# A change to a kernel

A Trainium2 kernel in raw Bass. Each change is traced through the code before it is run; then its result is given, and at the end why.

## The inputs

From the reference program:

~~~python
D_MODEL = 1024
BATCH = 1
SEQ = 256
DEPTH = 1
HG_HEADS = 8
HG_DK = 128
HG_DV = 128
HG_WIDTH = HG_HEADS * HG_DK
HG_VWIDTH = HG_HEADS * HG_DV
HG_CHUNK = 64
NSA_HEADS = 16
NSA_KV = 4
NSA_GROUP = NSA_HEADS // NSA_KV
NSA_DH = 64
NSA_WIDTH = NSA_HEADS * NSA_DH
NSA_KVW = NSA_KV * NSA_DH
CMP_LEN = 32
CMP_STRIDE = 16
CMP_HIDDEN = 256
SEL_BLOCK = 64
SEL_TOPK = 16
WINDOW = 512
Q_BLOCK = 64
ROPE_THETA = 500000.0
ROPE_DIM = NSA_DH // 4
D_FF = 4 * D_MODEL
PLE_DIM = 256
EPS = 1e-6
NEG = -1e30
IN_SIZES = [HG_WIDTH, HG_WIDTH, HG_VWIDTH, HG_VWIDTH,
            NSA_WIDTH, 6 * NSA_KVW, 3 * NSA_HEADS,
            D_MODEL, D_MODEL]
N_IN = int(sum(IN_SIZES))
SPLIT_POINTS = [int(v) for v in np.cumsum(IN_SIZES)[:-1]]
HEAD_DIM = 64
MOBA_HEADS = 8
MOBA_BLOCK = 256
MOBA_TOPK = 3
DSA_HEADS = 8
DSA_MAX_TOPK = 256
IDX_HEADS = 8
IDX_DIM = 64
N_GROUPS = 4
EXPERTS_PER_GROUP = 8
N_EXPERTS = N_GROUPS * EXPERTS_PER_GROUP
EXPERT_TOPK = 2
EXPERT_FF = 512
Q_CHUNK = 128
def setup_inputs(seed=0):
    out = dict(first_inputs(seed))
    for name, value in second_inputs(seed + 1).items():
        if name != "x":
            out[name + "_2"] = value
    return out
def setup_inputs(seed=0):
    import zlib
    import numpy as np
    out = dict(_drawn_inputs(seed))
    spreads = {}
    factors = {'cmp_pe_k': 6.751,
     'g_mix_2': 5.526,
     'g_ffn_2': 2.842,
     'b_group_2': 7.408,
     'b_expert_2': 8.0,
     'g_final_2': 2.839}
    for name, (base, spread) in spreads.items():
        noise = np.random.default_rng([zlib.crc32(name.encode()), seed]).standard_normal(out[name].shape)
        drawn = base * np.exp(spread * noise) if base else spread * noise
        out[name] = jnp.asarray(drawn.astype(out[name].dtype))
    for name, factor in factors.items():
        out[name] = (out[name] * factor).astype(out[name].dtype)
    return out
~~~

## The kernel

This version passes the check below. Parts that the changes do not touch are left out, as marked.

~~~python
import math
from contextlib import ExitStack
import numpy as np
import concourse.bass as bass
from concourse import mybir
TAPS = False
F32 = mybir.dt.float32
I32 = mybir.dt.int32
U32 = mybir.dt.uint32
ALU = mybir.AluOpType
ACT = mybir.ActivationFunctionType
AX = mybir.AxisListType
T = 256
# ... lines 14 to 42 left out
class Queue:
    def __init__(self, sem):
        self.sem, self.n, self.items, self.reached = sem, 0, [], {}
    def wait(self, *tokens):
# ... lines 47 to 52 left out
    def op(self, fn, *tokens):
        self.wait(*tokens)
        self.n += 1
        self.items.append((fn, self.sem))
        return self.now()
    def group(self, fns, *tokens):
        self.wait(*tokens)
        for fn in fns[:-1]:
            self.items.append((fn, None))
        return self.op(fns[-1])
    def dma(self, out, in_, sem, total, *tokens):
        self.wait(*tokens)
        self.items.append((lambda e: e.dma_start(out, in_), (sem, 16)))
        return (sem, total)
    def now(self):
        return (self.sem, self.n) if self.n else None
    def part(self):
        self.saved, self.before, self.items, self.ways = (self.n, dict(self.reached)), self.items, [], []
# ... lines 71 to 85 left out
    def emit(self, eng, items):
        for fn, s in items:
            if fn is None:
                eng.wait_ge(s[0], s[1])
# ... lines 90 to 95 left out
def build(nc, A, out):
    ctx = ExitStack()
    with ctx:
        def sb(name, cols, dt=F32, parts=128):
            return ctx.enter_context(nc.sbuf_tensor(name, [parts, cols], dt))
        def sem(name):
            return ctx.enter_context(nc.semaphore(name))
        ring = [sb(f"ring{i}", 4096) for i in range(NR)]
        AR = sb("arena", 14 * 2048)
        def U(i, n=1, off=0):
            return AR[:, i * 2048 + off:i * 2048 + off + int(n * 2048)]
        misc, carved = sb("misc", 4192), {"n": 0}
        def carve(n):
            carved["n"] += n
            return misc[:, carved["n"] - n:carved["n"]]
        cst = sb("cst", C_N)
        PS = [ctx.enter_context(nc.psum_tensor(f"ps{i}", [128, 1024], F32)) for i in range(4)]
# ... lines 113 to 119 stand in the diff
        s_col0 = sem("s_col0")
        pe, act, dve, pool, sp = Queue(s_pe), Queue(s_act), Queue(s_dve), Queue(s_pool), Queue(None)
        ident = cst[:, C_ID:C_ID + 128]
        X = U(0).rearrange("p (m n) -> p m n", m=2)
        cols = sb("cols", 32)
        lbrow = sb("lbrow", 128, parts=16)
# ... lines 126 to 129 left out
        rowb = [carve(1024), sb("rowb1", 1024)]
# ... lines 131 to 139 left out
        def slab(src, a, slot=None):
            k = slot
            if slot is None:
                k = order[at_slab["n"] % len(order)]
                at_slab["n"] += 1
            loads[k] += 1
            n = src.shape[-1]
            tok = sp.dma(ring[k][:, 0:n], src, s_slab[k], 16 * loads[k], slab_users[k])
            return ring[k][:, 0:n].rearrange("p (a n) -> p a n", a=a), tok, k
        def done(k, tok):
            slab_users[k] = tok
        w_in, w_in2 = A["w_in"], A["w_in_2"]
        def late_loads():
            sp.dma(lbrow[:, :], A["hg_lb_logits"].rearrange("a (h p) -> (a h) p", p=128), s_rows, 0)
            sp.dma(gnb[:, :], A["hg_gnorm"][0].partition_broadcast(128), s_rows, 0)
            for i, n in enumerate(("cmp_pe_k", "cmp_pe_v")):
                sp.dma(peb[:, i * 16:i * 16 + 16], A[n + "_t"], s_rows, 0)
            sp.dma(smallw[:, 0:384], A["w_in_gate"], s_rows, 0)
            for i, n in enumerate(("cmp_wk2", "cmp_wv2")):
# ... lines 159 to 165 stand in the diff
            return (s_rows, 16 * 12)
        unit_users = [None] * 4
        at = {"unit": 0}
        kept = set()
        def unit():
            while at["unit"] % 4 in kept:
                at["unit"] += 1
            i = at["unit"] % 4
            at["unit"] += 1
            return PS[i], i
        def mm(out_, l, r, s, e, skip=False):
            return lambda q: q.matmul(out_, l, r, start=s, stop=e, skip_group_check=skip)
        def tr(out_, in_, k=128):
            return lambda q: q.transpose(out_, in_, cst[0:k, C_ID:C_ID + k])
        tapsem = sem("tap")
        taps = []
        def tap(name, ap, *tokens):
            if TAPS:
                taps.append(name)
                o = nc.dram_tensor("tap_" + name, list(ap.shape), F32, kind="ExternalOutput").ap()
                sp.dma(o, ap, tapsem, 0, *tokens)
                for q_ in (pe, act, dve, pool):
                    q_.wait((tapsem, 16 * len(taps)))
        st = sb("stats", 64)
        def rsqrt(v, y, t, tok):
            tok = dve.op(lambda q: q.tensor_scalar(y.bitcast(I32), v.bitcast(I32), -0.5, 1597463007.0, ALU.mult, ALU.add), tok)
            tok = dve.op(lambda q: q.tensor_scalar(v, v, -0.5, None, ALU.mult), tok)
            for _ in range(3):
                tok = dve.op(lambda q: q.tensor_tensor(t, y, y, ALU.mult), tok)
                tok = dve.op(lambda q: q.tensor_tensor(t, t, v, ALU.mult), tok)
                tok = dve.op(lambda q: q.scalar_tensor_tensor(y, t, 1.5, y, ALU.add, ALU.mult), tok)
# ... lines 197 to 200 left out
        def rsqrt1(v, y, t, tok):
            tok = dve.op(lambda q: q.tensor_scalar(y.bitcast(I32), v.bitcast(I32), -0.5, 1597463007.0, ALU.mult, ALU.add), tok)
            tok = dve.op(lambda q: q.tensor_scalar(v, v, -0.5, None, ALU.mult), tok)
            for _ in range(3):
                tok = dve.op(lambda q: q.scalar_tensor_tensor(t, y, v, y, ALU.mult, ALU.mult), tok)
                tok = dve.op(lambda q: q.scalar_tensor_tensor(y, t, 1.5, y, ALU.add, ALU.mult), tok)
            return tok
        def row_scale(src, r0, tokens):
            out_ = []
            for m in range(2):
                tok = act.op(lambda q, m=m: q.activation(junk[:, :], src[:, m, :], ACT.Square, accum_out=column(m)),
                             tokens[m], act.now(), dve.now() if m == 0 else None)
# ... lines 213 to 238 stand in the diff
                n = len(part)
                for j, (cs, P, t) in enumerate(part):
                    w = cs.stop - cs.start
                    ta = act.op(lambda q, P=P, j=j, w=w, m=m: q.activation(junk[:, 0:w], P, ACT.Square, accum_out=column(6 + 2 * m + j)),
                                t, act.now(), dve.now() if (m, j) == (0, 0) else None)
                v, y, x = column(6 + 2 * m), column(m), column(4 + m)
                t = ta
                if n == 2:
                    t = dve.op(lambda q, v=v, m=m: q.tensor_tensor(v, v, column(7 + 2 * m), ALU.add), t)
                if rs is not None:
                    r2 = column(10 + m)
                    t = dve.op(lambda q, r2=r2, m=m: q.tensor_tensor(r2, column(rs + m), column(rs + m), ALU.mult), t)
                    t = dve.op(lambda q, r2=r2, v=v: q.tensor_scalar(v, v, r2, 1.0 / D, ALU.mult, ALU.mult), t)
                    t = dve.op(lambda q, r2=r2, v=v: q.tensor_scalar(v, v, r2, EPS, ALU.mult, ALU.add), t)
                else:
                    t = dve.op(lambda q, v=v: q.tensor_scalar(v, v, 1.0 / D, EPS, ALU.mult, ALU.add), t)
                t = rsqrt1(v, y, x, t)
                if rs is not None:
                    t = dve.op(lambda q, y=y, r2=r2: q.tensor_tensor(y, y, r2, ALU.mult), t)
                res = []
                for cs, P, _ in part:
                    a = dve.op(lambda q, P=P, cs=cs, y=y, m=m: q.scalar_tensor_tensor(dst[:, m, cs], P, y, row[:, cs], ALU.mult, ALU.mult), t, t_row)
                    h = (cs.start + cs.stop) // 2
# ... lines 262 to 275 stand in the diff
            return unit_users[i]
        def project_t(W, tok_w, k, rhs, toks, evac):
            P, i = unit()
            fns = []
            for j in range(4):
                for c in range(8):
                    fns.append(mm(P[:, j * 256:j * 256 + 256], W[:, c, j * 128:j * 128 + 128], rhs[:, c, :], c == 0, c == 7))
            t = pe.group(fns, tok_w, toks, unit_users[i])
# ... lines 284 to 289 stand in the diff
                if m == 0:
                    held["s"] = slab(src, nk)
                W, tw, k = held["s"]
                P, i = unit()
                t = pe.group([mm(P[:, 0:512], lhs[:, c, m * 128:m * 128 + 128], W[:, c, :], c == 0, c == nk - 1) for c in range(nk)],
                             tw, toks, unit_users[i])
                if m:
                    done(k, t)
                unit_users[i] = evac(P[:, 0:512], m, t)
            return [lambda: step(0), lambda: step(1)]
        def gate_steps(src, Gd, r, got, guard):
            steps = []
            for i in range(2):
                def ev(P, m, t, i=i):
                    a = act.op(lambda q: q.activation(Gd[:, m, i * 512:i * 512 + 512], P, ACT.Sigmoid, scale=column(r + m)), t, guard)
                    got[m].append(a)
                    return a
                steps += halves(src(i), XT, 8, t_u, ev)
            return steps
        def weigh_steps(src, lhs, nk, toks, Gd, got, into=None, total=None):
            steps = []
            for i in range(2):
                def ev(P, m, t, i=i):
                    g = Gd[:, m, i * 512:i * 512 + 512]
                    a = dve.op(lambda q: q.tensor_tensor(g, P, g, ALU.mult), t, got[m])
                    if into is None:
                        total[m].append(a)
                    else:
                        o = into[:, m, i * 512:i * 512 + 512]
                        total[m].append(pool.op(lambda q: q.tensor_tensor(o, o, g, ALU.add), a, total[m]))
# ... lines 320 to 339 stand in the diff
                kept.discard(x)
        def scaled_to(dst, r, toks_list, *more):
            def f(P, t):
                out_ = []
                for m in range(2):
                    p, d, c = P[:, m * 512:m * 512 + 512], dst[:, m, :], column(r + m)
                    if m:
                        out_.append(act.op(lambda q, p=p, d=d, c=c: q.activation(d, p, ACT.Copy, scale=c), t, list(more)))
                    else:
                        out_.append(dve.op(lambda q, p=p, d=d, c=c: q.tensor_scalar(d, p, c, None, ALU.mult), t, list(more)))
# ... lines 350 to 352 left out
        def pm(P):
            return P[:, :].rearrange("p (m n) -> p m n", m=2)
        XT = U(1).rearrange("p (c t) -> p c t", c=8)
# ... lines 356 to 360 left out
        SC1, SC1Q, SC2, SC3, SC4 = 32, 34, 36, 38, 40
        t_u = turn(X, XT, cols[:, 0:8], [[t_x0, t_id], [t_x1, t_id]], t_col0)
        t_rs = row_scale(X, SC1, [t_x0, t_x1])
# ... lines 364 to 414 left out
        t_small = late_loads()
# ... lines 416 to 418 left out
        P, i = unit()
# ... lines 420 to 422 left out
        unit_users[i] = t
# ... lines 424 to 446 left out
        t1 = dve.op(lambda q: q.tensor_copy(rr[:, :].unsqueeze(2), Lc[:, :, 15:16]), tB)
# ... lines 448 to 450 left out
        t2 = dve.op(lambda q: q.tensor_tensor(g3[:, :, 0:7], r3[:, :, 1:8], r3[:, :, 0:7], ALU.subtract), t1)
        t2 = dve.op(lambda q: q.tensor_tensor(g3[:, :, 0:7], g3[:, :, 0:7], last, ALU.add), t2)
# ... lines 453 to 461 left out
        V = U(6).rearrange("p (m n) -> p m n", m=2)
# ... lines 463 to 506 left out
            def ev(P, m, t):
                d, c = dst[:, m, :], column(r + m)
                if m:
                    a = act.op(lambda q: q.activation(d, P, ACT.Copy, scale=c), t, list(more))
                else:
                    a = dve.op(lambda q: q.tensor_scalar(d, P, c, None, ALU.mult), t, list(more))
                toks.append(a)
                return a
# ... lines 515 to 596 left out
        GA = U(7).rearrange("p (m n) -> p m n", m=2)
        GB = U(6).rearrange("p (m n) -> p m n", m=2)
        ga_t, gb_t, mg_t = [[], []], [[], []], [[], []]
# ... lines 600 to 615 left out
        qt_toks = [heads_t(lambda j, m=m: NQ[:, m, j * 128:j * 128 + 128], QT, 8, m, nq_toks, hg_over) for m in range(2)]
# ... lines 617 to 624 left out
        for n, (off, dst) in {"kc": (0, KCT), "vc": (256, VCT), "ks": (512, KST), "kw": (1024, KWT)}.items():
# ... lines 626 to 653 left out
        P, i = unit()
# ... lines 655 to 658 left out
        unit_users[i] = t_gt
# ... lines 660 to 668 left out
        for j, (n, src, wn) in enumerate((("kc", KCT, "cmp_wk1"), ("vc", VCT, "cmp_wv1"))):
# ... lines 670 to 682 left out
        P, i = unit()
        t = pe.group([mm(P[64 * j:64 * j + 60, 0:256], FL[j][:, l * 60:l * 60 + 60], cw[j][0][:, l, :], l == 0, l == 15)
                      for l in range(16) for j in range(2)], cw[0][1], cw[1][1], flat, unit_users[i])
        for _, _, k in cw:
# ... lines 687 to 689 left out
        unit_users[i] = t_hr
        fillers += gate_steps(lambda i: w_in[15 + i], GB, SC1, gb_t, [flat, t_yat])
        fill(1)
        P, i = unit()
# ... lines 694 to 700 left out
        P, i = unit()
# ... lines 702 to 714 left out
        fns = []
# ... lines 716 to 720 left out
        tv = pe.group(fns, tr4)
# ... lines 722 to 728 left out
        unit_users[i] = t_vcm[-1]
# ... lines 730 to 850 left out
        ob_tok = {0: [cmp_t[0]], 1: [cmp_t[1]]}
        csel = sb("csel", 16)
        def fin_nsa(branch):
            def f(m, heads, P, su, t):
                H = len(heads)
# ... lines 856 to 869 left out
        for br, KTT, voff, kn in ((1, KST, 768, "ks"), (2, KWT, 1280, "kw")):
            for m in range(2):
                for h0 in range(0, 16, 8 // (m + 1)):
                    hs = list(range(h0, h0 + 8 // (m + 1)))
                    jobs.append(attention(
                        m, hs, qr_of,
                        lambda h, nk, KTT=KTT: KTT[64 * (h % 2):64 * (h % 2) + 64, h // 4, 0:nk],
                        lambda h, kt, voff=voff: KV[:, kt, voff + (h // 4) * 64:voff + (h // 4) * 64 + 64],
                        cmask[:, 128:256] if m == 0 else cmask[:, 0:256], PT1, fin_nsa(br),
                        qrt_toks, qt_toks, kd[kn], t_cm, kv_toks, cmp_t))
        pipeline(jobs, 2)
# ... lines 881 to 958 stand in the diff
                a = act.op(lambda q, P=P, m=m, cs=cs: q.activation(GB[:, m, cs], P, ACT.Sigmoid), t)
                a = dve.op(lambda q, m=m, cs=cs: q.tensor_tensor(MG[:, m, cs], EP[:, m, cs], GB[:, m, cs], ALU.mult), a, t_ep, t_h2)
                res.append((cs, MG[:, m, cs], a))
# ... lines 962 to 970 stand in the diff
                a = cst[:, x + m * 32:x + m * 32 + 32]
                t_tab = dve.op(lambda q, a=a, m=m: q.tensor_scalar(a, a, column(SC3 + m), None, ALU.mult), t_rs)
        names = ("qi", "qa", "ka", "qb", "kb", "va", "vb")
        place = {"qa": 0, "ka": 1, "va": 2, "qb": 3, "kb": 4, "vb": 5, "qi": 6}
        dstT = {"qa": U(2, 0.5), "ka": U(2, 0.5, 1024), "qb": U(3, 0.5), "kb": U(3, 0.5, 1024), "qi": U(4, 0.5)}
        dstV = {"va": U(5, 0.5), "vb": U(5, 0.5, 1024)}
        STG = [U(9, 0.5), U(9, 0.5, 1024)]
# ... lines 978 to 982 left out
        def rope_full(dst, P3, nh, *tokens):
# ... lines 984 to 993 left out
            b2 = pool.op(lambda q: q.tensor_tensor(d4[:, :, :, 32:64], tt[2], tt[3], ALU.add))
            rt_free[0] = b2
            return a, b2
        def turn4(n, S, b2):
            T4 = dstT[n].rearrange("p (c t) -> p c t", c=4)
            P2, i2 = unit()
            fns = [tr(P2[:, (m * 4 + c) * 128:(m * 4 + c) * 128 + 128], S[:, m, c * 128:c * 128 + 128]) for m in range(2) for c in range(4)]
            t2 = pe.group(fns, b2, unit_users[i2])
            r = []
            for m in range(2):
                pv = P2[:, m * 512:m * 512 + 512].rearrange("p (c t) -> p c t", c=4)
                sc = 0.125 if n in ("qa", "qb") else 1.0
                r.append(act.op(lambda q, m=m, pv=pv: q.activation(T4[:, :, m * 128:m * 128 + 128], pv, ACT.Copy, scale=sc), t2, t_u))
            unit_users[i2] = r[-1]
            return r, t2
        ki = sb("ki", 256)
# ... lines 1010 to 1019 stand in the diff
        a, b2 = rope_full(ki3[:, :, 0:64], pm(P)[:, :, 0:64], 1, t)
        unit_users[i] = a
# ... lines 1022 to 1028 stand in the diff
                tV[n] = tl
            else:
                b = nst % 2
                nst += 1
                S = STG[b].rearrange("p (m n) -> p m n", m=2)
                hold = {}
                def ev(P, t, S=S, b=b, hold=hold):
# ... lines 1036 to 1042 stand in the diff
                tT[n2], t2 = turn4(n2, S2_, b2)
                stg_free[bb] = t2
            if j == 2:
                t_row3 = sp.dma(rowb[1][:, :], A["g_final_2"].partition_broadcast(128), s_late, 16, t_h2)
            if j == 1:
                KIT = U(4, 0.125, 1024)
                P, i = unit()
                t = pe.group([tr(P[:, m * 128:m * 128 + 128], ki3[:, m, :]) for m in range(2)], b3, unit_users[i])
                t_ki = act.op(lambda q, P=P: q.activation(KIT, P[:, 0:256], ACT.Copy), t, t_u)
# ... lines 1052 to 1060 left out
        GA2 = U(11).rearrange("p (m n) -> p m n", m=2)
        GB2 = U(10).rearrange("p (m n) -> p m n", m=2)
        ga_t, gb_t, mg_t = [[], []], [[], []], [[], []]
        fillers += gate_steps(lambda i: w_in2[7 + i], GA2, SC3, ga_t, t_u)
        for m in range(2):
            nk = 128 * (m + 1)
# ... lines 1067 to 1069 left out
            RLV = RL[:, 0:8 * nk].rearrange("p (h s) -> p h s", h=8)
            t = None
            for h0 in range(0, 8, 8 // (m + 1)):
                H = 8 // (m + 1)
# ... lines 1074 to 1077 left out
                for par in range(2):
                    pv = P[:, par * 512:par * 512 + 512].rearrange("p (h s) -> p h s", h=H // 2)
# ... lines 1080 to 1101 left out
        def fin2(w):
            def f(m, heads, P, su, t):
                H = len(heads)
# ... lines 1105 to 1141 left out
        M2T = U(12).rearrange("p (c t) -> p c t", c=8)
        for step in (weigh_steps(lambda i: A["w_proj_a_2"][i], OT[0], 4, ot, GA2, ga_t, None, mg_t)
                     + weigh_steps(lambda i: A["w_proj_b_2"][i], OT[1], 4, ot, GB2, gb_t, GA2, mg_t)):
# ... lines 1145 to 1163 left out
        wide = lambda n, e, x=None: slab(A[n][e], 8, x)
        deep = lambda e, x=None: slab(A["w2_2"][e], 8, x)
        deep_half = lambda e, n: slab(A["w2_2"][e][:, n * 2048:n * 2048 + 2048], 4)
        early = {}
        def take(n, e, x=None):
            early[(n, e)] = deep(e, x) if n == "w2_2" else wide(n, e, x)
        slab_users[NR + 4] = t_ot
        take("w3_2", 3, NR + 4)
# ... lines 1172 to 1187 stand in the diff
            if x is not None:
                slab_users[x] = pe_out
            take(n[:2] + "_2", e, x)
        order[:] = [early[x][2] for x in (("w1_2", 0), ("w3_2", 0), ("w1_2", 1), ("w3_2", 1), ("w1_2", 2), ("w3_2", 2), ("w2_2", 0), ("w2_2", 1), ("w1_2", 3), ("w3_2", 3))]
        at_slab["n"] = 0
        rw = routw[:, :].rearrange("p (c n) -> p c n", c=8)
        P, i = unit()
        t = pe.group([mm(P[:, m * 512:m * 512 + 36], XT[:, c, m * 128:m * 128 + 128], rw[:, c, :], c == 0, c == 7)
                      for m in range(2) for c in range(8)], t_t, t_small, unit_users[i])
# ... lines 1197 to 1203 left out
        unit_users[i] = t
# ... lines 1205 to 1220 left out
        P, i = unit()
# ... lines 1222 to 1228 left out
        unit_users[i] = t
# ... lines 1230 to 1243 left out
        def final(Y, tokens):
# ... lines 1245 to 1248 left out
            sp.wait((s_out, 32))
# ... lines 1250 to 1254 left out
        def fours():
# ... lines 1256 to 1296 left out
            def up(k):
                b = k % 2
                out_ = []
                for n in ("w1_2", "w3_2"):
                    W = [early.get((n, e)) or wide(n, e) for e in range(4 * k, 4 * k + 4)]
# ... lines 1302 to 1321 left out
            def down(k):
                b = k % 2
                es = range(4 * k, 4 * k + 4)
                if k < NG - 1:
                    W = [early.get(("w2_2", e)) or deep(e) for e in es]
                    W = [[(w[:, 4 * n:4 * n + 4, :], tw, x) for w, tw, x in W] for n in range(2)]
                else:
                    W = [[deep_half(e, n) for e in es] for n in range(2)]
# ... lines 1330 to 1508 left out
        t_t = turn(M2, XT, cols[:, 24:32], t)
# ... lines 1510 to 1551 left out
        if taps:
            sp.wait((tapsem, 16 * len(taps)))
# ... lines 1554 to 1580 left out
        k, width = w.shape
# ... lines 1582 to 1612 left out
~~~

## The check

Each version is built for the chip and then run in the instruction-level simulator with its race detector on. The run must end, and the outputs must be finite and agree with the reference within bounds. A version can fail by a data race, a semaphore race, a deadlock, NaN or inf, wrong values, a read of memory that it has not written, or a refusal by the build. The simulator fills memory that was never written with NaN and refuses most reads of bytes that still belong to an earlier tile.

## Change 1, to the kernel above

~~~diff
--- before.py
+++ after.py
@@ -113,7 +113,7 @@
         s_pe, s_act, s_dve, s_pool = sem("s_pe"), sem("s_act"), sem("s_dve"), sem("s_pool")
         s_slab = [sem(f"s_slab{i}") for i in range(NR + 5)]
         s_c, s_x, s_rows, s_w, s_out = (sem(n) for n in ("s_c", "s_x", "s_rows", "s_w", "s_out"))
-        s_row2 = sem("s_row2")
+        s_row1, s_row2, s_idx = sem("s_row1"), sem("s_row2"), sem("s_idx")
         s_late = sem("s_late")
         s_x1 = sem("s_x1")
         s_id = sem("s_id")
@@ -159,7 +159,7 @@
                 sp.dma(wk2[:, i * 128:i * 128 + 128].rearrange("p (c n) -> p c n", c=2),
                        A[n][0].rearrange("(c p) n -> p c n", p=128), s_rows, 0)
             sp.dma(rowb[0][:, :], A["norm_post_mix"][0].partition_broadcast(128), s_rows, 0)
-            sp.dma(rowb[1][:, :], A["norm_post_mlp"][0].partition_broadcast(128), s_rows, 0)
+            sp.dma(rowb[1][:, 0:512].rearrange("p (m n) -> p m n", m=2), A["p"][0, 0].rearrange("(m p) n -> p m n", p=128), s_rows, 0)
             sp.dma(routw[:, :], A["w_route"], s_rows, 0)
             sp.dma(routb[:, 0:4], A["b_group_2"][0].partition_broadcast(128), s_rows, 0)
             sp.dma(routb[:, 4:36], A["b_expert_2"][0].partition_broadcast(128), s_rows, 0)
@@ -213,26 +213,25 @@
                 tok = dve.op(lambda q, m=m: q.tensor_scalar(column(m), column(m), 1.0 / D, EPS, ALU.mult, ALU.add), tok)
                 out_.append(rsqrt1(column(m), column(r0 + m), column(4 + m), tok))
             return out_
+        def turn_half(src, dst, scale, m, *tokens):
+            P, i = unit()
+            t = pe.group([tr(P[:, c * 128:c * 128 + 128], src[:, m, c * 128:c * 128 + 128]) for c in range(8)],
+                         list(tokens), unit_users[i])
+            o = dst[:, :, m * 128:m * 128 + 128]
+            pv = P[:, :].rearrange("p (c t) -> p c t", c=8)
+            if scale is None:
+                if m:
+                    r = act.op(lambda q: q.activation(o, pv, ACT.Copy), t)
+                else:
+                    r = dve.op(lambda q: q.tensor_copy(o, pv), t)
+            else:
+                b = scale.unsqueeze(2).broadcast_to([128, 8, 128])
+                r = dve.op(lambda q: q.tensor_tensor(o, pv, b, ALU.mult), t)
+            unit_users[i] = r
+            return r
         def turn(src, dst, scale, tokens, also=None):
-            toks = []
-            for m in range(2):
-                P, i = unit()
-                t = pe.group([tr(P[:, c * 128:c * 128 + 128], src[:, m, c * 128:c * 128 + 128]) for c in range(8)],
-                             tokens[m], also, unit_users[i])
-                o = dst[:, :, m * 128:m * 128 + 128]
-                pv = P[:, :].rearrange("p (c t) -> p c t", c=8)
-                if scale is None:
-                    if m:
-                        r = act.op(lambda q, o=o, pv=pv: q.activation(o, pv, ACT.Copy), t)
-                    else:
-                        r = dve.op(lambda q, o=o, pv=pv: q.tensor_copy(o, pv), t)
-                else:
-                    b = scale.unsqueeze(2).broadcast_to([128, 8, 128])
-                    r = dve.op(lambda q, o=o, pv=pv, b=b: q.tensor_tensor(o, pv, b, ALU.mult), t)
-                unit_users[i] = r
-                toks.append(r)
-            return toks
-        def norm_add(parts, dst, row, t_row, rs=None):
+            return [turn_half(src, dst, scale, m, tokens[m], also) for m in range(2)]
+        def norm_add(parts, dst, row, t_row, rs=None, each=None):
             out_ = []
             for m in range(2):
                 part = parts(m)
@@ -262,14 +261,14 @@
                     for eng, c2 in ((pool, slice(cs.start, h)), (dve, slice(h, cs.stop))):
                         res.append(eng.op(lambda q, c2=c2, m=m: q.tensor_tensor(X[:, m, c2], X[:, m, c2], dst[:, m, c2], ALU.add), a))
                 out_.append(res)
+                if each is not None:
+                    each(m, res)
             return out_
         def project(W, tok_w, k, lhs, nk, toks, evac, width=512):
             P, i = unit()
-            fns = []
             for m in range(2):
-                for c in range(nk):
-                    fns.append(mm(P[:, m * 512:m * 512 + width], lhs[:, c, m * 128:m * 128 + 128], W[:, c, :], c == 0, c == nk - 1))
-            t = pe.group(fns, tok_w, toks, unit_users[i])
+                t = pe.group([mm(P[:, m * 512:m * 512 + width], lhs[:, c, m * 128:m * 128 + 128], W[:, c, :], c == 0, c == nk - 1)
+                              for c in range(nk)], tok_w, toks[m], unit_users[i])
             if k is not None:
                 done(k, t)
             unit_users[i] = evac(P, t)
@@ -284,6 +283,87 @@
             done(k, t)
             unit_users[i] = evac(P, t)
             return unit_users[i]
+        def quarters(A):
+            n = A.shape[1] // 2
+            return A[:, 0:n, 0:128], A[:, n:2 * n, 0:128], A[:, 0:n, 128:256], A[:, n:2 * n, 128:256]
+        def token_sums(eng, A, S, tok0, tok1, free):
+            A11, A12, A21, A22 = quarters(A)
+            S1, S2, S3, S4 = S
+            out_ = {1: (A11, tok0), 2: (A12, tok0), 4: (A22, tok1)}
+            def sums(tok1=tok1):
+                t1 = eng.op(lambda q: q.tensor_tensor(S1, A21, A22, ALU.add), tok1, tok0, free)
+                t2 = eng.op(lambda q: q.tensor_tensor(S2, S1, A11, ALU.subtract), t1)
+                t3 = eng.op(lambda q: q.tensor_tensor(S3, A11, A21, ALU.subtract))
+                t4 = eng.op(lambda q: q.tensor_tensor(S4, A12, S2, ALU.subtract), t2)
+                out_.update({3: (S4, t4), 4: (A22, tok1), 5: (S1, t1), 6: (S2, t2), 7: (S3, t3)})
+            return out_, sums
+        def weight_sums(B11, B12, B21, B22, T, loaded, free):
+            T1, T2, T4 = T
+            tok = {n: loaded for n in (1, 2, 3)}
+            def first():
+                tok[5] = dve.op(lambda q: q.tensor_tensor(T1, B12, B11, ALU.subtract), loaded, free.get(5))
+            def second():
+                tok[6] = dve.op(lambda q: q.tensor_tensor(T2, B22, T1, ALU.subtract), tok[5], free.get(6))
+            def third():
+                tok[7] = dve.op(lambda q: q.tensor_tensor(B12, B22, B12, ALU.subtract), tok[5])
+            def fourth():
+                tok[4] = dve.op(lambda q: q.tensor_tensor(T4, B21, T2, ALU.subtract), tok[6], free.get(4))
+            return {1: B11, 2: B21, 3: B22, 4: T4, 5: T1, 6: T2, 7: B12}, tok, [first, second, third, fourth]
+        def product(out_, a, b, start, turned):
+            n = a.shape[1]
+            if turned:
+                return [mm(out_[:, j * 128:j * 128 + 128], b[:, c, j * 128:j * 128 + 128], a[:, c, :], start and c == 0 and j == 0, c == n - 1, True)
+                        for j in range(4) for c in range(n)]
+            return [mm(out_, a[:, c, :], b[:, c, :], start and c == 0, c == n - 1, True) for c in range(n)]
+        def pair_job(ws, T, free):
+            (W0_, t0, k0), (W1_, t1, k1) = ws
+            B, tok, ops = weight_sums(W0_[:, 0:4], W1_[:, 0:4], W0_[:, 4:8], W1_[:, 4:8], T, [t0, t1], free)
+            return {"B": B, "tok": tok, "ops": ops, "k": (k0, k1), "free": free}
+        def seven(job, S, tmp, tmp_free, turned, put, nxt, between=None):
+            B, tok = job["B"], job["tok"]
+            (PB, ib), (PA, ia) = unit(), unit()
+            kept.add(ia)
+            kept.add(ib)
+            O, Y, Z, V = PA[:, 0:512], PA[:, 512:1024], PB[:, 0:512], PB[:, 512:1024]
+            x, z, v, u = tmp
+            free = nxt["free"] if nxt else {}
+            def go(n, out_, start, *tokens):
+                a, ta = S[n]
+                return pe.group(product(out_, a, B[n], start, turned), ta, tok[n], list(tokens))
+            def ahead(n):
+                if nxt:
+                    nxt["ops"][n]()
+            t1 = go(1, O, True, unit_users[ia])
+            tx = act.op(lambda q: q.activation(x, O, ACT.Copy), t1, tmp_free)
+            t2 = go(2, Y, True)
+            done(job["k"][0], t2)
+            c11 = put(0, 0, lambda o: dve.op(lambda q: q.tensor_tensor(o, Y, x, ALU.add), t2, tx))
+            if between:
+                between()
+            t5 = go(5, Z, True, unit_users[ib])
+            tz = act.op(lambda q: q.activation(z, Z, ACT.Copy), t5, tmp_free)
+            free[5] = t5
+            ahead(0)
+            t6 = go(6, O, False, tx)
+            tu = act.op(lambda q: q.activation(u, O, ACT.Copy), t6, tmp_free)
+            free[6] = t6
+            ahead(1)
+            t7 = go(7, V, True)
+            tv = act.op(lambda q: q.activation(v, V, ACT.Copy), t7, tmp_free)
+            tzv = pool.op(lambda q: q.tensor_tensor(z, z, v, ALU.add), tz, tv)
+            ahead(2)
+            t3 = go(3, Z, False, tz)
+            done(job["k"][1], t3)
+            c22 = put(1, 1, lambda o: dve.op(lambda q: q.tensor_tensor(o, z, u, ALU.add), tu, tzv))
+            c12 = put(0, 1, lambda o: dve.op(lambda q: q.tensor_tensor(o, Z, u, ALU.add), t3, tu))
+            t4 = go(4, V, False, tv)
+            c21 = put(1, 0, lambda o: dve.op(lambda q: q.tensor_tensor(o, V, u, ALU.add), t4, tu))
+            free[4] = t4
+            ahead(3)
+            unit_users[ia], unit_users[ib] = [c11, tu], [c12, c21, tv]
+            kept.discard(ia)
+            kept.discard(ib)
+            return [c11, c12, c21, c22]
         def halves(src, lhs, nk, toks, evac):
             held = {}
             def step(m):
@@ -320,20 +400,36 @@
                     return a
                 steps += halves(src(i), lhs, nk, toks, ev)
             return steps
-        def by_tile(src, lhs, toks):
+        def by_tile(src, lhs):
             U2 = [unit(), unit()]
             for y in U2:
                 kept.add(y[1])
-            parts = [[], []]
-            for i in range(2):
-                W, tw, k = slab(src(i), 8)
-                for m in range(2):
+            ws = [slab(src(i), 8) for i in range(2)]
+            def half(m, toks):
+                part = []
+                for i, (W, tw, k) in enumerate(ws):
                     o = U2[m][0][:, i * 512:i * 512 + 512]
                     t = pe.group([mm(o, lhs[:, c, m * 128:m * 128 + 128], W[:, c, :], c == 0, c == 7) for c in range(8)],
                                  tw, toks, unit_users[U2[m][1]])
-                    parts[m].append((slice(i * 512, i * 512 + 512), o, t))
-                done(k, t)
-            return parts, [y[1] for y in U2]
+                    part.append((slice(i * 512, i * 512 + 512), o, t))
+                    if m:
+                        done(k, t)
+                return part
+            return half, [y[1] for y in U2]
+        def weigh_by_half(src, lhs, half_ready, Gd, got, into, total):
+            ws = [slab(src(i), 8) for i in range(2)]
+            for m in range(2):
+                toks = half_ready(m)
+                for i, (W, tw, k) in enumerate(ws):
+                    P, x = unit()
+                    t = pe.group([mm(P[:, 0:512], lhs[:, c, m * 128:m * 128 + 128], W[:, c, :], c == 0, c == 7) for c in range(8)],
+                                 tw, toks, unit_users[x])
+                    if m:
+                        done(k, t)
+                    g = Gd[:, m, i * 512:i * 512 + 512]
+                    o = into[:, m, i * 512:i * 512 + 512]
+                    unit_users[x] = a = dve.op(lambda q, P=P, g=g: q.tensor_tensor(g, P[:, 0:512], g, ALU.mult), t, got[m])
+                    total[m].append(pool.op(lambda q, o=o, g=g: q.tensor_tensor(o, o, g, ALU.add), a, total[m]))
         def release(ii, tokens):
             for m, x in enumerate(ii):
                 unit_users[x] = tokens[m]
@@ -881,78 +977,147 @@
         tap("yb", U(11), ob_tok[0], ob_tok[1])
         while fillers:
             fillers.pop(0)()
-        YBT = U(3).rearrange("p (c t) -> p c t", c=8)
-        t_ybt = turn(U(11).rearrange("p (m n) -> p m n", m=2), YBT, None, [ob_tok[0], ob_tok[1]], qt_toks)
-        for step in weigh_steps(lambda i: A["w_branch_b"][i], YBT, 8, t_ybt, GB, gb_t, GA, mg_t):
-            step()
-        def wout(wname, M, MTt, mg_):
-            t_mt = turn(M, MTt, None, mg_)
-            return by_tile(lambda i: A[wname][i], MTt, t_mt)
-        MG = U(10).rearrange("p (m n) -> p m n", m=2)
-        MTT = U(4).rearrange("p (c t) -> p c t", c=8)
-        parts, ii = wout("w_out", GA, MTT, [mg_t[0], mg_t[1]])
-        t_h = norm_add(lambda m: parts[m], MG, rowb[0], t_small)
-        release(ii, t_h)
-        tap("h1", U(0), t_h)
-        GB = U(6).rearrange("p (m n) -> p m n", m=2)
         EP = U(9).rearrange("p (m n) -> p m n", m=2)
-        PP = U(8, 0.25).rearrange("p (m n) -> p m n", m=2)
-        PTT = U(8, 0.25, 512).rearrange("p (c t) -> p c t", c=2)
-        idxw = U(13)[:, 0:576]
-        t_h1 = t_h
-        t_row2 = (s_row2, 48)
-        t_v = turn(X, XT, cols[:, 8:16], t_h)
-        t_rs = row_scale(X, SC2, t_h)
-        FF = U(2, 4).rearrange("p (c t) -> p c t", c=32)
-        ff_toks = []
-        for i in range(8):
-            W, tw, k = slab(A["w_up"][i], 8)
-            def ev(P, t, i=i):
-                o = U(2, 0.5, i * 1024)
-                r = act.op(lambda q: q.activation(o, P[:, :], ACT.Relu), t, pe.now())
-                ff_toks.append(pool.op(lambda q: q.tensor_tensor(o, o, o, ALU.mult), r))
-                return r
-            project_t(W, tw, k, XT, t_v, ev)
-            if i == 3:
-                sp.dma(rowb[0][:, :], A["norm_ple"][0].partition_broadcast(128), s_row2, 0, t_h1)
-                sp.dma(PP, A["p"][0, 0].rearrange("(m p) n -> p m n", p=128), s_row2, 0, t_h1)
-                sp.dma(idxw[:, :], A["w_in_2_idx"], s_row2, 0, t_h1)
+        PP = rowb[1][:, 0:512].rearrange("p (m n) -> p m n", m=2)
+        PTT = rowb[1][:, 512:1024].rearrange("p (c t) -> p c t", c=2)
         P, i = unit()
         t = pe.group([tr(P[:, (m * 2 + c) * 128:(m * 2 + c) * 128 + 128], PP[:, m, c * 128:c * 128 + 128]) for m in range(2) for c in range(2)],
-                     t_row2, unit_users[i])
+                     t_small, unit_users[i])
         ptt = []
         for m in range(2):
             ptt.append(act.op(lambda q, m=m, P=P: q.activation(PTT[:, :, m * 128:m * 128 + 128],
                                                               P[:, m * 256:m * 256 + 256].rearrange("p (c t) -> p c t", c=2), ACT.Copy), t))
         unit_users[i] = ptt[-1]
-        PY = [unit(), unit()]
-        t_y = [None, None]
-        for s_ in range(8):
+        att_over = [pe.now(), act.now(), dve.now(), pool.now()]
+        W, tw, k = slab(A["w_ple"], 2)
+        t_ep = []
+        def ev_ple(P, t, i=0):
+            t_ep.append(act.op(lambda q: q.activation(EP[:, :, i * 512:i * 512 + 512], pm(P), ACT.Copy), t, att_over))
+            return t_ep[-1]
+        for i in range(2):
+            project(W[:, :, i * 512:i * 512 + 512], tw, None, PTT, 2, ptt, lambda P, t, i=i: ev_ple(P, t, i))
+        pe_ple = pe.now()
+        done(k, pe_ple)
+        YBT = U(3).rearrange("p (c t) -> p c t", c=8)
+        OBN = U(11).rearrange("p (m n) -> p m n", m=2)
+        weigh_by_half(lambda i: A["w_branch_b"][i], YBT, lambda m: turn_half(OBN, YBT, None, m, ob_tok[m], qt_toks), GB, gb_t, GA, mg_t)
+        pe_ybt = pe.now()
+        MG = U(10).rearrange("p (m n) -> p m n", m=2)
+        MTT = U(4).rearrange("p (c t) -> p c t", c=8)
+        tiled, ii = by_tile(lambda i: A["w_out"][i], MTT)
+        parts = [tiled(m, turn_half(GA, MTT, None, m, mg_t[m])) for m in range(2)]
+        t_row1 = sp.dma(rowb[1][:, :], A["norm_post_mlp"][0].partition_broadcast(128), s_row1, 16, pe_ple, ptt)
+        idxw = U(13)[:, 0:576]
+        t_idx = sp.dma(idxw[:, :], A["w_in_2_idx"], s_idx, 16, att_over)
+        four = lambda v: v.rearrange("p (c n) -> p c n", c=4)
+        TB = [four(U(x)) for x in (12, 8, 11)]
+        def next_job(srcs, free):
+            return pair_job([slab(w, 8) for w in srcs], TB, free)
+        job = next_job([A["w_up"][0], A["w_up"][1]], {n: [att_over, pe_ybt] for n in (4, 5, 6)})
+        for op in job["ops"]:
+            op()
+        t_v = []
+        def turn_first(m, res):
+            unit_users[ii[m]] = res
+            kept.discard(ii[m])
+            if m == 0:
+                t_v.append(turn_half(X, XT, cols[:, 8:16], 0, res))
+        t_h = norm_add(lambda m: parts[m], MG, rowb[0], t_small, None, turn_first)
+        tap("h1", U(0), t_h)
+        t_h1 = t_h
+        GB = U(6).rearrange("p (m n) -> p m n", m=2)
+        FF = U(2, 4).rearrange("p (c t) -> p c t", c=32)
+        SV = [four(U(6)[:, j * 512:j * 512 + 512]) for j in range(4)]
+        tmp = [U(10)[:, j * 512:j * 512 + 512] for j in range(4)]
+        tmp4 = [four(v) for v in tmp]
+        tmp_free = [dve.now(), pool.now()]
+        S, sums = token_sums(dve, XT, SV, t_v[0], None, pe.now())
+        def rest_of_up():
+            t_v.append(turn_half(X, XT, cols[:, 8:16], 1, t_h[1]))
+            sums(t_v[1])
+        ff_toks = {}
+        for i in range(4):
+            nxt = next_job([A["w_up"][2 * i + 2], A["w_up"][2 * i + 3]], {}) if i < 3 else None
+            def put(m, n, add, i=i):
+                s_ = 2 * i + n
+                o = FF[:, 4 * s_:4 * s_ + 4, m * 128:m * 128 + 128]
+                r = add(o)
+                a = act.op(lambda q: q.activation(o, o, ACT.Relu), r)
+                ff_toks[s_, m] = pool.op(lambda q: q.tensor_tensor(o, o, o, ALU.mult), a)
+                return r
+            tmp_free = seven(job, S, tmp4, tmp_free, True, put, nxt, rest_of_up if i == 0 else None)
+            job = nxt
+            if i == 0:
+                t_rs = row_scale(X, SC2, t_h)
+            if i == 1:
+                t_row2 = sp.dma(rowb[0][:, :], A["norm_ple"][0].partition_broadcast(128), s_row2, 16, t_h1)
+        banks = [PS[x][:, h * 512:h * 512 + 512] for x in range(4) for h in range(2)]
+        M_ = dict(zip((1, 2, 6, 5, 3, 7, 4), banks))
+        two_ = lambda v: v.rearrange("p (c n) -> p c n", c=2)
+        TD = [[two_(U(x, 0.5, h * 1024)) for x in (12, 8, 11)] for h in range(2)]
+        SD = [[two_(U(6)[:, (4 * h + j) * 256:(4 * h + j) * 256 + 256]) for j in range(4)] for h in range(2)]
+        t_free = [{n: pe.now() for n in (4, 5, 6)} for _ in range(2)]
+        s_free = [pe.now(), pe.now()]
+        downs = {}
+        def down_job(s_):
             W, tw, k = slab(A["w_down"][s_], 4)
-            for m in range(2):
-                fns = [mm(PY[m][0][:, n * 512:n * 512 + 512], FF[:, 4 * s_ + c, m * 128:m * 128 + 128],
-                          W[:, c, n * 512:n * 512 + 512], s_ == 0 and c == 0, s_ == 7 and c == 3) for n in range(2) for c in range(4)]
-                t = pe.group(fns, tw, ff_toks[s_], unit_users[PY[m][1]])
-                t_y[m] = t
-            done(k, t)
-        for y in PY:
-            kept.add(y[1])
-        W, tw, k = slab(A["w_ple"], 2)
-        pe_part = []
-        for i in range(2):
-            project(W[:, :, i * 512:i * 512 + 512], tw, None, PTT, 2, ptt, lambda P, t_: pe_part.append((P, (at["unit"] - 1) % 4, t_)))
-        done(k, pe.now())
-        parts = [[(slice(n * 512, n * 512 + 512), PY[m][0][:, n * 512:n * 512 + 512], [t_y[m], t_rs]) for n in range(2)] for m in range(2)]
-        t_h = norm_add(lambda m: parts[m], MG, rowb[1], t_small, SC2)
-        release([y[1] for y in PY], t_h)
-        t_ep = []
-        for i, (P, x, t) in enumerate(pe_part):
-            t_ep.append(act.op(lambda q, P=P, i=i: q.activation(EP[:, :, i * 512:i * 512 + 512], pm(P), ACT.Copy), t))
-            unit_users[x] = t_ep[-1]
+            b = s_ % 2
+            S, sums = token_sums(pool, FF[:, 4 * s_:4 * s_ + 4, :], SD[b], ff_toks[s_, 0], ff_toks[s_, 1], s_free[b])
+            sums()
+            B, tok, ops = weight_sums(W[:, 0:2, 0:512], W[:, 0:2, 512:1024], W[:, 2:4, 0:512], W[:, 2:4, 512:1024], TD[b], tw, t_free[b])
+            for op in ops:
+                op()
+            downs[s_] = S, B, tok, k
+        mt = {}
+        def down_products(s_, ns):
+            S, B, tok, k = downs[s_]
+            b = s_ % 2
+            for n in ns:
+                a, ta = S[n]
+                mt[n] = pe.group([mm(M_[n], a[:, c, :], B[n][:, c, :], s_ == 0 and c == 0, s_ == 7 and c == 1) for c in range(2)],
+                                 ta, tok[n], unit_users if s_ == 0 else None)
+                if n in (4, 5, 6):
+                    t_free[b][n] = mt[n]
+            done(k, mt[n])
+            s_free[b] = mt[n]
+        down_job(0)
+        for s_ in range(6):
+            down_job(s_ + 1)
+            down_products(s_, (1, 2, 6, 5, 3, 7, 4))
+        down_job(7)
+        for ns in ((1, 2, 6, 5, 3), (7, 4)):
+            for s_ in (6, 7):
+                down_products(s_, ns)
+                for n in ns:
+                    mt[n, s_] = mt[n]
+        u2, u3, u5, m1 = [U(10)[:, j * 512:j * 512 + 512] for j in range(4)]
+        YC = U(2).rearrange("p (m n) -> p m n", m=2)
+        c11, c12, c21, c22 = YC[:, 0, 0:512], YC[:, 0, 512:1024], YC[:, 1, 0:512], YC[:, 1, 512:1024]
+        def plus(o, a, b, *tokens):
+            return dve.op(lambda q: q.tensor_tensor(o, a, b, ALU.add), list(tokens))
+        def half_of_y(m):
+            if m == 0:
+                tm = act.op(lambda q: q.activation(m1, M_[1], ACT.Copy), mt[1], tmp_free)
+                y["11"] = plus(c11, M_[2], m1, mt[2], tm)
+                y["2"] = plus(u2, M_[6], m1, mt[6], tm)
+                y["5"] = plus(u5, M_[5], u2, mt[5], y["2"])
+                y["12"] = plus(c12, M_[3], u5, mt[3], y["5"])
+            else:
+                y["3"] = plus(u3, M_[7], u2, mt[7], y["2"])
+                y["22"] = plus(c22, M_[5], u3, y["3"])
+                y["21"] = plus(c21, M_[4], u3, mt[4], y["3"])
+                unit_users[:] = [[y[n] for n in ("11", "2", "12", "3", "22", "21")]] * 4
+            return [(slice(n * 512, n * 512 + 512), YC[:, m, n * 512:n * 512 + 512], [y[str(m + 1) + str(n + 1)], t_rs[m]]) for n in range(2)]
+        y, parts = {}, []
+        gated = {}
+        def gate_half(m, res):
+            if m == 0:
+                gated["half"], gated["ii"] = by_tile(lambda i: A["w_ple_gate"][i], XT)
+            parts.append(gated["half"](m, turn_half(X, XT, None, m, res)))
+        t_h = norm_add(half_of_y, U(4).rearrange("p (m n) -> p m n", m=2), rowb[1], t_row1, SC2, gate_half)
         tap("h2", U(0), t_h)
         t_h2 = t_h
-        t_ht = turn(X, XT, None, t_h)
-        parts, ii = by_tile(lambda i: A["w_ple_gate"][i], XT, t_ht)
+        ii = gated["ii"]
         def weighed(m):
             res = []
             for cs, P, t in parts[m]:
@@ -962,9 +1127,28 @@
             unit_users[ii[m]] = a
             kept.discard(ii[m])
             return res
-        t_h = norm_add(weighed, MG, rowb[0], t_row2)
+        t_u, first = [], {}
+        iw3 = idxw[:, :].rearrange("p (c n) -> p c n", c=8)
+        def begin(m, res):
+            if m == 0:
+                t_u.append(turn_half(X, XT, cols[:, 16:24], 0, res))
+                at["unit"] += 1
+                first["slab"] = W, tw, k = slab(w_in2[6], 8)
+                (P, i), (PF, fi) = first["units"] = unit(), unit()
+                kept.add(i)
+                kept.add(fi)
+            else:
+                W, tw, k = first["slab"]
+                (P, i), (PF, fi) = first["units"]
+                t_u.append(turn_half(X, XT, cols[:, 16:24], 1, res))
+            s_ = slice(m * 128, m * 128 + 128)
+            first["idx"] = pe.group([mm(P[:, m * 512:m * 512 + 72], XT[:, c, s_], iw3[:, c, :], c == 0, c == 7) for c in range(8)],
+                                    t_idx, t_u[m], unit_users[i])
+            first["qi"] = pe.group([mm(PF[:, m * 512:m * 512 + 512], XT[:, c, s_], W[:, c, :], c == 0, c == 7) for c in range(8)],
+                                   tw, unit_users[fi])
+        t_h = norm_add(weighed, MG, rowb[0], t_row2, None, begin)
+        done(first["slab"][2], first["qi"])
         tap("h3", U(0), t_h)
-        t_u = turn(X, XT, cols[:, 16:24], t_h)
         t_rs = row_scale(X, SC3, t_h)
         for m in range(2):
             for x in (C_C2, C_S2):
@@ -1010,10 +1194,10 @@
         ki3 = ki[:, :].rearrange("p (m n) -> p m n", m=2)
         wi = sb("wi", 16)
         wi3 = wi[:, :].rearrange("p (m n) -> p m n", m=2)
-        iw3 = idxw[:, :].rearrange("p (c n) -> p c n", c=8)
-        P, i = unit()
-        t = pe.group([mm(P[:, m * 512:m * 512 + 72], XT[:, c, m * 128:m * 128 + 128], iw3[:, c, :], c == 0, c == 7)
-                      for m in range(2) for c in range(8)], t_row2, t_u, unit_users[i])
+        (P, i), (PF, fi) = first["units"]
+        kept.discard(i)
+        kept.discard(fi)
+        t = first["idx"]
         for m in range(2):
             t_wi = dve.op(lambda q, P=P, m=m: q.tensor_scalar(wi3[:, m, :], P[:, m * 512 + 64:m * 512 + 72], column(SC3 + m), 512.0 ** -0.5,
                                                               ALU.mult, ALU.mult), t)
@@ -1022,7 +1206,8 @@
         b3 = pool.op(lambda q: q.tensor_copy(ki3[:, :, 64:128], ki3[:, :, 0:64]), b2)
         pend = []
         for j, n in enumerate(names):
-            W, tw, k = slab(w_in2[place[n]], 8)
+            if j:
+                W, tw, k = slab(w_in2[place[n]], 8)
             if n in dstV:
                 tl = []
                 project(W, tw, k, XT, 8, t_u, scaled_to(dstV[n].rearrange("p (m n) -> p m n", m=2), SC3, tl, t_u))
@@ -1036,7 +1221,10 @@
                     a, b2 = rope_full(S, pm(P), 8, t, stg_free[b])
                     hold["b2"] = b2
                     return a
-                project(W, tw, k, XT, 8, t_u, ev)
+                if j == 0:
+                    unit_users[fi] = ev(PF, first["qi"])
+                else:
+                    project(W, tw, k, XT, 8, t_u, ev)
                 pend.append((n, S, hold["b2"], b))
             while len(pend) > 1 or (pend and j == len(names) - 1):
                 n2, S2_, b2, bb = pend.pop(0)
@@ -1172,16 +1360,18 @@
         slab_users[NR + 3] = t_ot
         take("w1_2", 0, NR + 3)
         slab_users[NR] = slab_users[NR + 1] = [ga_t, gb_t, mg_t, pe_proj, t_dm]
-        parts, ii = wout("w_out_2", GA2, M2T, [mg_t[0], mg_t[1]])
+        tiled, ii = by_tile(lambda i: A["w_out_2"][i], M2T)
+        parts = [tiled(m, turn_half(GA2, M2T, None, m, mg_t[m])) for m in range(2)]
         pe_out = pe.now()
         take("w3_2", 0, NR)
         take("w1_2", 1, NR + 1)
-        t_h = []
+        t_h, t_t = [], []
         for m in range(2):
             t_h.append([dve.op(lambda q, m=m, cs=cs, P=P: q.tensor_tensor(X[:, m, cs], P, X[:, m, cs], ALU.add), t) for cs, P, t in parts[m]])
-        release(ii, t_h)
+            unit_users[ii[m]] = t_h[m]
+            kept.discard(ii[m])
+            t_t.append(turn_half(X, XT, cols[:, 24:32], m, t_h[m]))
         tap("x2", U(0), t_h)
-        t_t = turn(X, XT, cols[:, 24:32], t_h)
         t_rs = row_scale(X, SC4, t_h)
         for n, e, x in (("w3_1", 1, None), ("w1_2", 2, None), ("w3_2", 2, None), ("w2_0", 0, None), ("w2_1", 1, NR + 2),
                         ("w1_3", 3, None)):
~~~

### Trace

1. Hunks in order.
- Semaphores `s_row1`, `s_idx` are added.
- `late_loads` puts `p` in `rowb[1][:, 0:512]` instead of `norm_post_mlp`.
- `turn` is split into `turn_half`; `norm_add` gains `each`, called per half; `project` waits on `toks[m]`.
- New: `token_sums`, `weight_sums`, `product`, `pair_job`, `seven` (seven-product multiplication over two PSUM units).
- `by_tile` now returns a per-half function; `weigh_by_half` is new.
- The middle section is rewritten: `w_ple` early, `w_up` by `seven`, `w_down` by seven banks `M_` over all of `PS`, gate by `gate_half`, second layer begun in `begin`.
- The `idx`/`qi` products move into `begin`; `w_out_2` goes by halves.

2. `late_loads` counts. lbrow, gnb, peb twice, smallw, wk2 twice, rowb twice, routw and routb twice make 12 DMAs, so `(s_rows, 16 * 12)` still holds. `PP` is read after `t_small`. `norm_post_mlp` is later loaded over `PP`/`PTT` with waits on `pe_ple` and `ptt`: the transposes and `w_ple` matmuls precede `pe_ple` on PE, and the ACT writes are in `ptt`. `norm_add` waits on `t_row1`. `s_row1`, `s_row2` and `s_idx` each carry one DMA of 16, so each full count has one meaning.

3. `project` with `toks[m]`. Printed callers pass two-element lists (`t_u`, `ptt`). Other callers are left out, as is the body of `Queue.wait` that handles nested tokens.

4. Algebra in `seven`. O=P1, x=P1, Y=P2, so c11=P1+P2. O then gains P6, so u=P1+P6. z=P5+P7, giving c22=z+u. Z=P5+P3, giving c12=Z+u. V=P7+P4, giving c21=V+u. `T4` is B21−T2, the negative of the usual form, which matches the plus sign. The values are right.

5. PSUM flags in `product`, turned. Only j=0, c=0 carries start. The Trainium skill's PSUM page says that it clears the bits of the whole 2 KiB bank over the written quadrants; later j blocks find clear bits and overwrite, then add. Each of O, Y, Z, V is its own bank. P6 waits `tx`, P3 waits `tz` and P4 waits `tv`, so no bank is read while being extended.

6. Operand shapes. `tmp4` gives `x` as [128,4,128] while `O` is [128,512], and `put` gives a 3-D `o` beside 2-D `Y`. Would the builder refuse that? Element counts agree (512 per partition); no printed line shows a shape check. This stays a risk rather than a finding.

7. Slab reuse around `seven`. `done(job["k"][0], t2)` frees the W0 slot after product 2. Who else reads W0? `fourth` reads B21 = W0[:, 4:8] on DVE. For job 1 it is issued by `ahead(3)` in `seven` of trip 0, after c21. PE before t2 of trip 1 waits for `tok[1]` and `tok[2]` (the loads), the S[1] and S[2] tokens, and `unit_users`. Product 4 is the first to wait on `tok[4]`, after t2.

8. Units for step 7. Let `w_out` hold a and a+1; its two turns take a+2 and a+3. `turn_first` takes a. Trip 0 takes PB=a+1, PA=a+2; `between` takes a+3. Trip 1 takes PB=a, PA=a+1, whose users are `[c12, c21, tv]`. So t1 of trip 1 waits for c21, one DVE instruction before `fourth`. The DMA that next fills that slot waits only for t2, hence no token orders `fourth`'s read before it. NR is in a left-out line; the ten early slots suggest five, which makes the overwriting load `w_up[7]`. On time alone, `fourth` probably ends long before; on semaphores it is unordered. Trip 2 has the same shape.

9. `w_down`. `M_` maps products 1, 2, 6, 5, 3, 7, 4 onto banks 0 to 6: unit 0 holds M1 and M2, unit 1 M6 and M5, unit 2 M3 and M7, unit 3 M4. The first products wait for all `unit_users`. `t_free`, `s_free` and the last `done(k, mt[n])` cover T, S and ring reuse, as the last product issued per slab is the one recorded.

10. What protects these banks while `norm_add` consumes them? `norm_add` runs `part = parts(m)` inside its loop and `each(m, res)` at the end of each trip. Trip 0: `half_of_y(0)` reads M1, M2, M6, M5 and M3. Then `gate_half(0, res)` calls `by_tile` (units u, u+1) and `turn_half` (unit u+2). Trip 1: only then does `half_of_y(1)` issue the reads of M7, M5 and M4 and set `unit_users[:]`. None of the four units was put in `kept` for `M_`.

11. Real indices. `turn_half(…, 0)` transposes into all 1024 columns of unit u+2; `tiled(0)` fills unit u. If u is 0 or 2, unit 2 is overwritten while M7 is needed. If u is 1 or 3, units 1 and 3 lose M5 and M4. Each choice destroys a live bank. PE waits `res` of half 0 and stale `unit_users` from `seven`; the DVE reads `y["3"]`, `y["22"]`, `y["21"]` come after `res` in DVE order. Could a DVE wait order them? They wait for `mt[7]` and `mt[4]`, which are earlier PE counts; the copy that `turn_half` issues ahead of them on DVE waits for the transposes, so those come first, but nothing holds the matmuls of `tiled(0)` into unit u back until these reads are done. PE writing and DVE reading one bank at once is what the Trainium skill's PSUM page calls a collision.

12. Remaining places. `begin` keeps its two units, and `first["slab"]` is released after half 1 with no slab call between. In `w_out_2`, `tiled` finishes both halves before the adds, and each half's unit is released with its own tokens. These close.

13. Ranking. The slab slot freed at t2 comes first in program order and lacks an ordering edge. The overwriting of unread `M_` banks holds for every unit index and would also spoil values. Both are unordered accesses to one memory, so a data race is the expected first report. The mixed shapes in `seven` leave some chance of a build refusal.

Verdict before the run: it fails with a data race (chance of passing: 8 in 100).

### Result

The version failed with a data race.

~~~text
RaceCondition: Single-core race (core 0)
WRITE(ring3) without proper synchronization with prior op READ(ring3) which is DVE instruction #285, but this WRITE is only synchronized with DVE instructions through #284. The current op is SDMA packets on HWDGE queue of SP (qSPDynamicHW) engines 0,1,2,3,4,5,6,7,8,9,10,11,12,13,14,15 (#54 on engine 0).
Prior Instruction I-10848 : DVE TensorTensor wait:S[s_dve]>=280 out=[dt.float32@arena_set+22528:[[28672, 128], [1, 2048]]] in=[dt.float32@ring3_set+2048:[[4096, 128], [1, 2048]], dt.float32@arena_set+16384:[[28672, 128], [1, 2048]]] op=AluOpType.subtract  update:S[s_dve]++1
Current Instruction I-145 :  SP DMACopy wait:S[s_pe]>=148 out=[dt.float32@ring3_set:[[4096, 128], [1, 4096]]] in=[dt.float32@in_w_up_set+3670016:[[4096, 128], [1, 4096]]] queue=qSPDynamicHW mode=Copy oob_is_err=True cce_op=AluOpType.bypass single_packet=False ant_dge_precooked=True  update:S[s_slab3]+=16
~~~

## Trying a fix

Steps 7 and 8 found this: DVE #285 is `fourth` reading B21 in `ring3`; the SP load, `w_up[7]` by its offset, waits only s_pe>=148, the `t2` passed to `done`. The release needs `tok[4]` too. The bank overwrite of steps 10 and 11 is mended alongside.

~~~diff
--- before.py
+++ after.py
@@ -337,5 +337,5 @@
             tx = act.op(lambda q: q.activation(x, O, ACT.Copy), t1, tmp_free)
             t2 = go(2, Y, True)
-            done(job["k"][0], t2)
+            done(job["k"][0], [t2, tok[4]])
             c11 = put(0, 0, lambda o: dve.op(lambda q: q.tensor_tensor(o, Y, x, ALU.add), t2, tx))
             if between:
@@ -1096,4 +1096,9 @@
         def plus(o, a, b, *tokens):
             return dve.op(lambda q: q.tensor_tensor(o, a, b, ALU.add), list(tokens))
+        def rest_of_y():
+            y["3"] = plus(u3, M_[7], u2, mt[7], y["2"])
+            y["22"] = plus(c22, M_[5], u3, y["3"])
+            y["21"] = plus(c21, M_[4], u3, mt[4], y["3"])
+            unit_users[:] = [[y[n] for n in ("11", "2", "12", "3", "22", "21")]] * 4
         def half_of_y(m):
             if m == 0:
@@ -1103,9 +1108,4 @@
                 y["5"] = plus(u5, M_[5], u2, mt[5], y["2"])
                 y["12"] = plus(c12, M_[3], u5, mt[3], y["5"])
-            else:
-                y["3"] = plus(u3, M_[7], u2, mt[7], y["2"])
-                y["22"] = plus(c22, M_[5], u3, y["3"])
-                y["21"] = plus(c21, M_[4], u3, mt[4], y["3"])
-                unit_users[:] = [[y[n] for n in ("11", "2", "12", "3", "22", "21")]] * 4
             return [(slice(n * 512, n * 512 + 512), YC[:, m, n * 512:n * 512 + 512], [y[str(m + 1) + str(n + 1)], t_rs[m]]) for n in range(2)]
         y, parts = {}, []
@@ -1113,4 +1113,5 @@
         def gate_half(m, res):
             if m == 0:
+                rest_of_y()
                 gated["half"], gated["ii"] = by_tile(lambda i: A["w_ple_gate"][i], XT)
             parts.append(gated["half"](m, turn_half(X, XT, None, m, res)))
~~~

`tok[4]` exists before each `seven`, so the next load of that slot waits for `fourth` as well as product 2. `rest_of_y` reads M7, M5 and M4 and sets `unit_users` before the gate takes a unit, so PE waits for those reads. All added waits point to earlier instructions, so no cycle arises. A further race in the rewritten middle, or rounding from the seven products, remains the main risk. Chance of passing: 70 in 100.

The patched version passed the check.

The pass confirms that the two mends together are enough for the simulator; the patched version was not run on a chip. No message showed the bank fault, and no run tested `rest_of_y` alone, so its need rests on the code. The patch cures the slot fault. `rest_of_y` gives up an overlap: the half-0 gate's PE work now waits for the DVE reads of half 1. The seven-product scheme stays.

## Why change 1 failed

A slot may be refilled only after every reader on every engine, so the token given to `done` has to cover the last of them. The rule comes from `slab`, whose DMA waits for `slab_users[k]`. Before the change, `project_t` released `w_up` with the token of its PE group, and PE alone read the slab; `weight_sums` added DVE as a reader.

On a chip the engines synchronize only through semaphores, so the hole is real; whether bytes of `w_up[7]` are actually read in place of `w_up[2]` depends on timing and was not run.

The trace in hindsight. Steps 7 and 8 decided it, and the missing edge that they found is the one reported.

Step 8's "suggest five" was a guess with NR left out; the message bears out the load it named. Its "probably ends long before" is unsupported: no run timed `fourth` or the products. "Trip 2 has the same shape" is too strong: there PA is a+3, whose user is the turn from `between`, so t1 does not wait for c21. The read by `fourth` is unordered there as well. Step 7 leaves out `first`, which reads B11 of the same slot: in trip 1 the wait for c21 covers it, in trip 2 nothing does. `tok[4]` covers both, since `fourth` comes after `first` through `tok[6]` and `tok[5]`.

Step 6's doubt closes: the patched version keeps those mixed shapes and builds. Step 3 rested on left-out lines.

The second fault, of steps 10 and 11, was not reported, but the code supports it.

To carry over. Before a shared slot is freed, list every engine's reads and writes of it, including sums issued ahead for the next job, and check that the freeing tokens cover the last on each engine, directly or through other waits.
